# A change to a kernel

A Trainium2 kernel in raw Bass. Each change is traced through the code before it is run; then its result is given, and at the end why.

## The inputs

From the reference program:

~~~python
D_MODEL = 1024
BATCH = 1
SEQ = 256
DEPTH = 1
HEAD_DIM = 64
N_HEADS_FOX = 8
N_HEADS_MOBA = 8
FOX_WIDTH = N_HEADS_FOX * HEAD_DIM
MOBA_WIDTH = N_HEADS_MOBA * HEAD_DIM
MIX_WIDTH = FOX_WIDTH + MOBA_WIDTH
IN_WIDTH = 3 * FOX_WIDTH + 3 * MOBA_WIDTH + N_HEADS_FOX
Q_BLOCK = 128
MOBA_BLOCK = 256
MOBA_TOPK = 3
MOBA_Q_CHUNK = 64
NUM_BUCKETS = 32
MAX_DISTANCE = 128
N_EXPERTS = 32
TOP_K = 4
D_EXPERT = D_MODEL
SWIGLU_LIMIT = 7.0
SWIGLU_ALPHA = 1.702
EXPERT_ROW_BLOCK = 128
RMS_EPS = 1e-6
D_FF = 2816
F_GROUPS = 4
F_GROUP_CH = 128
F_WIDTH = F_GROUPS * F_GROUP_CH
DA_HEADS = 4
DA_HEAD_DIM = 64
DA_V_DIM = 2 * DA_HEAD_DIM
QK_WIDTH = DA_HEADS * 2 * DA_HEAD_DIM
V_WIDTH = DA_HEADS * DA_V_DIM
GATE_WIDTH = 2 * D_MODEL
IN_WIDTH_2 = F_WIDTH + 2 * QK_WIDTH + V_WIDTH + GATE_WIDTH
REL_BUCKETS = 32
REL_MAX_DIST = 128
NORM_EPS = 1e-6
SUBLN_EPS = 1e-5
_drawn_inputs = setup_inputs
def setup_inputs(seed=0):
    out = dict(first_inputs(seed))
    for name, value in second_inputs(seed + 1).items():
        if name != "x":
            out[name + "_2"] = value
    return out
def setup_inputs(seed=0):
    import zlib
    import numpy as np
    out = dict(_drawn_inputs(seed))
    spreads = {}
    factors = {'g_post_ffn': 3.39,
     'b_router': 2.841,
     'b_gate_up': 8.0,
     'b_down': 8.0,
     'ffn1_norm_2': 6.884,
     'mix_norm_2': 4.402,
     'lambda_q2_2': 37.52,
     'lambda_k2_2': 200.0,
     'subln_g_2': 179.325,
     'ffn2_norm_2': 29.562,
     'final_norm_2': 22.516,
     'rel_bias_2': 7.101,
     'lambda_k1_2': 4.118}
    for name, (base, spread) in spreads.items():
        noise = np.random.default_rng([zlib.crc32(name.encode()), seed]).standard_normal(out[name].shape)
        drawn = base * np.exp(spread * noise) if base else spread * noise
        out[name] = jnp.asarray(drawn.astype(out[name].dtype))
    for name, factor in factors.items():
        out[name] = (out[name] * factor).astype(out[name].dtype)
    return out
~~~

## The kernel

This version passes the check below. Parts that the changes do not touch are left out, as marked.

~~~python
import math
from contextlib import ExitStack
import concourse.bass as bass
import numpy as np
from concourse import mybir
F32 = mybir.dt.float32
I32 = mybir.dt.int32
U32 = mybir.dt.uint32
ALU = mybir.AluOpType
ACT = mybir.ActivationFunctionType
AX = mybir.AxisListType.X
P = 128
T = 256
TT = T // P
D = 1024
KT = D // P
HALF = 512
# ... lines 18 to 21 left out
CH = 32
NCH = T // CH
QUARTERS = P // CH
QC = D // QUARTERS
GR = P
NGR = T // GR
DFF = 2816
FT = DFF // P
# ... lines 30 to 32 left out
SLAB = KT * D
# ... lines 34 to 37 left out
R_C, R_GPM, R_GPF, R_F1, R_MN, R_F2, R_ADA, R_SUB, R_END = 0, 8, 16, 24, 32, 40, 48, 96, 97
# ... lines 39 to 45 left out
    for tt in range(TT):
# ... lines 47 to 59 left out
def two_blocks(nc, a, const1, const2, out):
    with ExitStack() as ctx:
# ... lines 62 to 64 left out
        def sem(name):
            if name not in sems:
                sems[name] = ctx.enter_context(nc.semaphore(name))
            return sems[name]
        PS = ctx.enter_context(nc.psum_tensor("PS", [P, 8, HALF], F32))
        ring = sb("ring", SLOTS * SLAB)
        X = sb("X", TT * D)[:, :].rearrange("p (t d) -> p t d", t=TT)
        XNf = sb("XN", TT * D)
        XN = XNf[:, :].rearrange("p (t d) -> p t d", t=TT)
# ... lines 74 to 81 left out
        VC = sb("veccols", 104)
        AB = sb("adacols", 32)
        ST = sb("stats", 96)
# ... lines 85 to 99 left out
        GGF = area(2048, D)
        GGM = area(3072, D)
# ... lines 102 to 104 left out
        V = [area(8192, TT, HALF), area(9216, TT, HALF)]
# ... lines 106 to 114 left out
        MR = [area(10240, D, parts=1), HTf[0:1, 0:D]]
        GB = HTf[0:64, D:2 * D].rearrange("p (a b) -> p a b", a=2)
# ... lines 117 to 121 left out
        MIXT = XNf[:, :].rearrange("p (k t) -> p k t", k=KT)
        YS = area(3072, NGR, D)
        GA = [area(5120 + QC * c, QC) for c in range(NCH)]
        HIDT = [area(5120 + QC * c, 2, P) for c in range(NCH)]
        BGU = area(7168, 2 * D)
# ... lines 127 to 137 left out
        BDN = area(4096, D, parts=NE)
# ... lines 139 to 150 left out
        FNR = area(3072, D)
        SGB = area(4096, KT, 2, T)
        QT2, KT2, V2 = area(8192, 4, T), area(9216, 4, T), area(10240, TT, HALF)
# ... lines 154 to 156 left out
        U2 = XNf[:, 0:1024].rearrange("p (t n) -> p t n", t=TT)
        GF = [XNf[:, 1024:1536], XNf[:, 1536:2048]]
        PA, PB = area(11264, TT, T), area(11776, TT, T)
        PT2 = area(12288, TT, T)
        ON = XNf[:, 0:1024].rearrange("p (t h v) -> p t h v", t=TT, h=4)
        OT = XNf[:, 1024:2048].rearrange("p (h t) -> p h t", h=4)
        MT = HT
        LAMR = area(12800, 4, DH, parts=1)
        MG = area(3072, HALF)
# ... lines 166 to 175 left out
        for part, g in enumerate(ADA):
            sources[g] = rows(a["w_ada"][0], 0, KT, part * D, D)
        for j, g in enumerate(WIN):
            sources[g] = rows(a["w_in"][0], 0, KT, j * D, D)
        sources[WOUT] = rows(a["w_out"][0], 0, KT, 0, D)
        for base, n in ((FF1, "ffn1"), (FF2, "ffn2")):
            for j in range(3):
                w = min(D, DFF - j * D)
                sources[base + 2 * j] = rows(a[n + "_wg_2"][0], 0, KT, j * D, w)
                sources[base + 2 * j + 1] = rows(a[n + "_wu_2"][0], 0, KT, j * D, w)
                sources[base + 6 + j] = rows(a[n + "_wd_2"][0], j * KT, w // P, 0, D)
        for j in range(4):
            sources[WIN2 + j] = rows(a["w_in_2"][0], 0, KT, j * D, D)
        sources[WFA] = rows(a["w_fourier_out_2"][0], 0, 4, 0, D)
        sources[WFA + 1] = rows(a["w_attn_out_2"][0], 0, 4, 0, D)
        sources[WOUT2] = rows(a["w_out_2"][0], 0, KT, 0, D)
        units = []
        made = {"A": 0, "D": 0}
        def unit(kind, slab, n0, eng, op, dst, tt=0, gate_tile=None, gate=0, guard=0):
# ... lines 195 to 198 left out
        def mark():
            return len(units), made["A"], made["D"]
# ... lines 201 to 207 left out
        q_units(WIN[0], 0, QT[0], "scale")
        q_units(WIN[0], HALF, KTT[0], "copy")
        v_units(WIN[1], 0, V[0])
        q_units(WIN[1], HALF, QT[1], "scale")
        q_units(WIN[2], 0, KTT[1], "copy")
        v_units(WIN[2], HALF, V[1])
        m1 = mark()
        def ffn_units(base):
            used = [0] * KT
            for j in range(3):
                n = min(KT, FT - j * KT)
                gates = [unit("T", base + 2 * j, t * P, "A", "silu", GS[:, t, :], guard=used[t]) for t in range(n)]
                for t in range(n):
                    used[t] = unit("T", base + 2 * j + 1, t * P, "D", "mul", HID[:, j * KT + t, :],
# ... lines 222 to 225 left out
        q_units(WIN2, HALF, QT2, "scale")
        q_units(WIN2 + 1, 0, KT2, "copy")
        v_units(WIN2 + 1, HALF, V2)
# ... lines 229 to 239 left out
        release[WOUT] = (sem("wo_mm"), 1)
        for b, base in enumerate((FF1, FF2)):
            for j in range(3):
                release[base + 6 + j] = (sem("down_mm"), 3 * b + j + 1)
        release[WFA] = release[WFA + 1] = (sem("branches_mm"), KT)
        release[WOUT2] = (sem("wo_mm"), 2)
# ... lines 246 to 249 left out
        def before(e, c=0):
# ... lines 251 to 260 left out
        def steps(eng, count, body, counted, n, size, value):
            body(0)
            def level(c):
                if c == n:
                    return
                with eng.If(count > size * c):
# ... lines 267 to 273 left out
        def chunks(eng, count, e, body, counted):
            steps(eng, count, body, counted, NCH, CH, lambda c: done(e, c))
        def groups(eng, count, e, body, counted):
            steps(eng, count, body, counted, NGR, GR, lambda g: g_done(e, g))
# ... lines 278 to 282 left out
        def _(sp):
            def expert_source(m, e):
# ... lines 285 to 287 left out
                return w[:, :, (m % 3) * D:(m % 3 + 1) * D]
            def load(g):
                if g >= SLOTS:
                    if MOE0 <= g - SLOTS < FF1:
                        m = g - SLOTS - MOE0
                        sp.wait_ge(expert_mm[m % 3], done(m // 3))
                    else:
                        sp.wait_ge(*release[g - SLOTS])
# ... lines 296 to 298 left out
                sp.dma_start(dst, src).then_inc(slot_full[g % SLOTS], 16)
            def small(dst, src, s):
                sp.dma_start(dst, src).then_inc(sem(s), 16)
            with nc.allow_non_contiguous_dma(reason="a few small vectors"):
                small(VROWS[R_C:R_C + 8], a["c"].rearrange("o (k p) -> (o k) p", p=P), "vec_in")
                for r, n in ((R_GPM, "g_pre_mix"), (R_GPF, "g_pre_ffn"), (R_F1, "ffn1_norm_2"), (R_MN, "mix_norm_2"),
                             (R_F2, "ffn2_norm_2"), (R_ADA, "b_ada"), (R_SUB, "subln_g_2")):
# ... lines 306 to 308 left out
                small(X, a["x"][0].rearrange("(t p) d -> p t d", p=P), "x_in")
# ... lines 310 to 313 left out
                sp.wait_ge(*release[WOUT])
# ... lines 315 to 322 left out
            with sp.Fori(0, NE // 4 - 1) as i:
                for j in range(12):
                    sp.wait_ge(expert_mm[j % 3], i * (4 * NCH) + done(j // 3))
                    g = MOE0 + SLOTS + j
                    m = SLOTS + j
                    e = i * 4 + m // 3
                    sp.dma_start(slab_view(g), expert_source(m, e)).then_inc(slot_full[g % SLOTS], 16)
            for g in range(MOE0 + 3 * NE - 8, N_SLABS):
                if g == FF1 + 8 + SLOTS:
                    sp.wait_ge(*release[g - SLOTS])
                    sp.dma_start(CS, const2[:, 0:4 * T].rearrange("p (t n) -> p t n", t=TT)).then_inc(sem("four_in"), 16)
                    sp.dma_start(CC, const2[:, 4 * T:5 * T].rearrange("p (a b) -> p a b", a=2)).then_inc(sem("four_in"), 16)
# ... lines 335 to 343 stand in the diff
                with nc.allow_non_contiguous_dma(reason="a few small vectors"):
                    pool.dma_start(dst, src).then_inc(sem(s), 16)
            load(MASK, const1[:, C_MASK:C_MASK + P], "mask_in")
            load(FLIP, const1[:, C_FLIP:C_FLIP + P], "mask_in")
            load(WF, a["w_in"][0][:, 3 * D:3 * D + 8].rearrange("(k p) n -> p k n", p=P), "wf_in")
            load(BROW, a["b_forget"], "wf_in")
            load(VALS[:, :].rearrange("p (o n) -> p o n", o=1),
                 bass.AP(tensor=a["rel_bias_2"].tensor, offset=a["rel_bias_2"].offset, ap=[[0, P], [P, 1], [1, P]]),
                 "vals_in")
            pool.wait_ge(sem("trow_ready"), 1)
# ... lines 354 to 357 left out
            for n, (part, g) in enumerate(((2, "g_post_mix"), (5, "g_post_ffn"))):
# ... lines 359 to 363 left out
                for h in range(2):
                    load(GB[32 * h:32 * h + 1, 0, :], a["b_ada"][:, part * D + h * HALF:part * D + (h + 1) * HALF], "gb_in")
                    load(GB[32 * h:32 * h + 1, 1, :], a[g][:, h * HALF:(h + 1) * HALF], "gb_in")
            pool.wait_ge(sem("wo_mm"), 1)
# ... lines 368 to 371 left out
            def link(ins):
                step[0] += 1
                ins.then_inc(sem("pool_step"), 1)
                pool.wait_ge(sem("pool_step"), step[0])
            pool.wait_ge(sem("pos_parts"), 1)
            for tt in range(TT):
                link(pool.tensor_scalar(REL[:, tt, :], POS_HF[:, 0:T], POS_HF[:, T + tt:T + tt + 1], 65536.0,
                                        ALU.subtract, ALU.mult))
            link(pool.tensor_copy(BK[:, 0, :], POS_LF[:, 0:T]))
            for tt in (1, 0):
                link(pool.tensor_scalar(BK[:, tt, :], BK[:, 0, :], POS_LF[:, T + tt:T + tt + 1], None, ALU.subtract))
            link(pool.tensor_tensor(REL, REL, BK, ALU.add))
            link(pool.tensor_scalar(BK, REL, 0.0, 16.0, ALU.is_gt, ALU.mult))
            link(pool.tensor_scalar(RTMP, BK, 0.125, -1.0, ALU.mult, ALU.add))
            link(pool.tensor_tensor(REL, REL, RTMP, ALU.mult))
            for step_at in TWO_SIDED:
# ... lines 388 to 394 stand in the diff
        def _(act):
            def load(dst, src, s):
                act.dma_start(dst, src).then_inc(sem(s), 16)
            load(IOTA[:, :], const1[:, C_IOTA:C_IOTA + P], "tri_in")
            load(TRI, const1[:, C_TRI:C_TRI + 2 * T].rearrange("p (t n) -> p t n", t=TT), "tri_in")
            def f(out_, in_, func=ACT.Copy, **kw):
                return nc.scalar.activation(out_, in_, func, **kw)
            def copy_units(u0, u1):
                for u in units[u0:u1]:
                    if u["eng"] != "A":
                        continue
                    src = PS[:, u["i"] % 4, 0:(T if u["kind"] == "T" else HALF)]
                    act.wait_ge(sem("unit_mm"), u["i"] + 1)
                    if u["guard"]:
                        act.wait_ge(sem("unit_D"), u["guard"])
                    if u["op"] == "scale":
                        ins = nc.scalar.mul(u["dst"], src, DH ** -0.5)
# ... lines 412 to 426 stand in the diff
                    act.wait_ge(sem("norm_turned"), KT // 2 * k + kt // 2 + 1)
                    src = PS[:, kt // 2, (kt % 2) * T:(kt % 2 + 1) * T]
                    if n == 0 and bias is not None:
                        act.wait_ge(sem("ada_cols"), 2 * (k + 1))
                    if bias is None:
                        ins = f(HT[:, kt, :], src, scale=scale[:, kt:kt + 1])
                    else:
                        ins = f(HT[:, kt, :], src, ACT.Identity, scale=scale[:, kt:kt + 1], bias=bias[:, kt:kt + 1])
                    ins.then_inc(sem("ht_A"), 1)
            def post_norm(k):
# ... lines 437 to 447 stand in the diff
            act.wait_ge(sem("forget_one"), 1)
            f(FEX[:, 0, :], FEX[:, 2, :], ACT.Ln).then_inc(sem("forget_ln"), 1)
            for t in range(NHEAD + 1):
                if t < NHEAD:
                    act.wait_ge(sem("att_max"), t + 1)
                    if t >= 2:
                        act.wait_ge(sem("att_turned"), t - 1)
                    b = t % 2
                    f(PR[b][:, 0:P], PS[:, b, 0:P], ACT.Exp, bias=ST[:, 16 + 2 * b:17 + 2 * b],
                      accum_out=ST[:, 20 + 2 * b:21 + 2 * b])
                    f(PR[b][:, P:3 * P], PS[:, b, P:3 * P], ACT.Exp, bias=ST[:, 17 + 2 * b:18 + 2 * b],
                      accum_out=ST[:, 21 + 2 * b:22 + 2 * b]).then_inc(sem("att_exp"), 1)
                if t >= 1:
                    h = t - 1
                    act.wait_ge(sem("att_turned"), h + 1)
                    if h >= 2:
                        act.wait_ge(sem("att_mixed"), h - 1)
# ... lines 465 to 471 stand in the diff
                  accum_out=RT[:, tt, 25:26]).then_inc(sem("router_exp"), 1)
            for h in range(2):
                act.wait_ge(sem("htok_mm"), 3 + h)
                f(XN[:, 1, h * HALF:(h + 1) * HALF], PS[:, 2 + h, :]).then_inc(sem("htok_A"), 1)
            for s in ("sig", "xt_sb", "hidt_sb", "sgt_sb", "y_A"):
                act.sem_inc(sem(s), 1)
            act.wait_ge(sem("routed"), 1)
            def gathered(e):
                def body(g):
                    act.wait_ge(sem("xt_mm"), g_done(e, g))
# ... lines 482 to 485 left out
            with act.Fori(0, NE // 4) as i:
                for q in range(4):
                    e = i * 4 + q
                    n = act.value_load(CNT[0:1, bass.ds(e, 1)], min_val=0, max_val=T)
                    def gate(c):
                        act.wait_ge(sem("gate_min"), done(e, c))
                        act.wait_ge(sem("gated"), before(e, c))
                        f(SIG, GC, ACT.Sigmoid, scale=1.702).then_inc(sem("sig"), 1)
# ... lines 494 to 501 left out
                    groups(act, n, e, selections, [sem("sgt_sb")])
                    def turn(c):
                        act.wait_ge(sem("hidt_mm"), done(e, c))
                        f(HIDT[c], PS[:, 2 + c % 2, 0:2 * P].rearrange("p (k j) -> p k j", k=2)).then_inc(sem("hidt_sb"), 1)
                    chunks(act, n, e, turn, [sem("hidt_sb")])
                    def result(c):
                        act.wait_ge(sem("expert_down_mm"), done(e, c))
                        for t in (2, 3):
                            ins = f(result_tile(c, t), PS[CH * t:CH * (t + 1), c % 2, 0:QC])
                        ins.then_inc(sem("y_A"), 1)
                    act.wait_ge(sem("y_zero"), 1)
# ... lines 513 to 521 stand in the diff
            for g in range(4):
                act.wait_ge(sem("four_mm"), g + 1)
                f(YT[:, g, :], PS[:, 6 + g % 2, 0:T]).then_inc(sem("four_sb"), 1)
            for t in range(8 + 1):
                if t < 8:
                    b = t % 2
                    act.wait_ge(sem("diff_max"), t + 1)
                    if t >= 2:
                        act.wait_ge(sem("diff_turned"), t - 1)
                    else:
                        act.wait_ge(sem("four_sb"), 4)
                        act.wait_ge(sem("four_mm"), 4)
                    for c in range(2):
                        ins = f((PA, PB)[b][:, c, :], PS[:, 2 * b + c, 0:T], ACT.Exp,
                                bias=ST[:, 28 + 2 * b + c:29 + 2 * b + c],
                                accum_out=ST[:, 32 + 2 * b + c:33 + 2 * b + c])
                    ins.then_inc(sem("diff_exp"), 1)
                if 1 <= t < 9:
                    s = t - 1
                    act.wait_ge(sem("diff_turned"), s + 1)
                    if s >= 2:
                        act.wait_ge(sem("diff_mixed"), s - 1)
                    f(PT2[:, s % 2, :], PS[:, 6 + s % 2, 0:T]).then_inc(sem("diff_turned_sb"), 1)
            act.wait_ge(sem("diff_mixed"), 8)
            for s in range(8):
                f(area(11264 + s * P, P), PS[:, 4 + s // 4, (s % 4) * P:(s % 4 + 1) * P], ACT.Square,
                  accum_out=ST[:, 40 + s:41 + s]).then_inc(sem("sub_ssq"), 1)
            act.wait_ge(sem("sub_ms"), 1)
# ... lines 550 to 558 stand in the diff
            def unit_products(u0, u1):
                for u in units[u0:u1]:
                    if u["i"] >= 4:
                        prev = units[u["i"] - 4]
                        pe.wait_ge(sem("unit_" + prev["eng"]), prev["ordinal"])
                    if units[u["i"] - 1]["slab"] != u["slab"] or u["i"] == u0:
                        slab_wait(pe, u["slab"])
                    w, bank = slab_view(u["slab"]), PS[:, u["i"] % 4, :]
                    for k in range(KT):
                        if u["kind"] == "T":
                            ins = mm(bank[:, 0:T], w[:, k, u["n0"]:u["n0"] + P], HT[:, k, :], start=k == 0, stop=k == KT - 1)
                        else:
                            ins = mm(bank, HT[:, k, u["tt"] * P:(u["tt"] + 1) * P], w[:, k, u["n0"]:u["n0"] + HALF],
# ... lines 572 to 584 stand in the diff
                w = slab_view(g)
                for tt in range(TT):
                    for h in range(2):
                        for k in range(nk):
# ... lines 589 to 594 stand in the diff
                if part:
                    pe.wait_ge(sem("ada_row"), part)
                w = slab_view(ADA[part])
                for k in range(KT):
                    for h in range(2):
                        ins = mm(PS[32 * h:32 * h + 1, 6, :], COND[:, k:k + 1], w[:, k, h * HALF:(h + 1) * HALF],
                                 start=k == 0, stop=k == KT - 1)
                ins.then_inc(sem("ada_rows_mm"), 1)
            def ada_cols(part):
                pe.wait_ge(sem("ada_row"), part + 1)
                if part == 3:
# ... lines 606 to 612 left out
            def ada_spread(part, h):
# ... lines 614 to 618 left out
                mm(PS[:, 7, :], ones[0:1, :], MR[1][:, h * HALF:(h + 1) * HALF], start=True,
# ... lines 620 to 634 left out
            norm(0)
# ... lines 636 to 697 left out
            by_token(MIXT, WOUT, KT, True, True, sem("wo_mm"))
            norm(1)
# ... lines 700 to 722 left out
            for tt in range(TT):
                for h in range(2):
                    ins = mm(PS[:, 4 + 2 * tt + h, :], GTT[:, tt * P:(tt + 1) * P], BDN[:, h * HALF:(h + 1) * HALF],
# ... lines 726 to 731 left out
            def gather(e):
                def body(g):
# ... lines 734 to 736 left out
                    for k in range(KT):
                        for tt in range(TT):
                            ins = mm(PS[:, k // 4, (k % 4) * GR:(k % 4 + 1) * GR], XN[:, tt, k * P:(k + 1) * P],
# ... lines 740 to 742 left out
            def quarters(bank, lhs, w, bias=None):
                if bias is not None:
                    col0, selector = bias
# ... lines 746 to 748 left out
                for k in range(KT):
                    for t in range(QUARTERS):
                        ins = mm(PS[CH * t:CH * (t + 1), bank, 0:QC], lhs(k), w[:, k, t * QC:(t + 1) * QC],
                                 start=bias is None and k == 0, stop=k == KT - 1)
# ... lines 753 to 760 left out
            with pe.Fori(0, NE // 4) as i:
                for q in range(4):
# ... lines 763 to 777 left out
                    def up(c):
                        if c >= 2:
                            pe.wait_ge(sem("up_clip"), done(e, c - 2))
                        quarters(2 + c % 2, slots(c), slab_view(MOE0 + 3 * q + 1), (D, ESEL[q % 2])).then_inc(sem("up_mm"), 1)
# ... lines 782 to 814 left out
                    def combine(g):
                        last = GR // CH * (g + 1) - 1
                        pe.wait_ge(sem("sgt_sb"), g_done(e, g))
                        pe.wait_ge(sem("y_D"), done(e, last))
                        pe.wait_ge(sem("y_A"), done(e, last))
                        for tt in range(TT):
                            for h in range(2):
                                ins = mm(PS[:, 4 + 2 * tt + h, :], SGT[g][:, tt * P:(tt + 1) * P],
                                         YS[:, g, h * HALF:(h + 1) * HALF], start=False, stop=False, skip_group_check=True)
                        ins.then_inc(sem("combined"), 1)
                    groups(pe, n, e, combine, [sem("combined")])
            def down_products(b, base, u1):
                for j in range(3):
                    nk = min(KT, FT - KT * j)
                    last = units[u1 - 1]["ordinal"] - (FT - KT * j - nk)
                    pe.wait_ge(sem("unit_D"), last)
                    slab_wait(pe, base + 6 + j)
                    by_token(HID[:, KT * j:KT * j + nk, :], base + 6 + j, nk, j == 0, j == 2, sem("down_mm"))
            norm(2)
            unit_products(m1[0], m2[0])
            down_products(0, FF1, m2[0])
            norm(3)
# ... lines 837 to 858 left out
            for t in range(8 + 2):
# ... lines 860 to 869 left out
                if t >= 2:
                    s = t - 2
                    pe.wait_ge(sem("diff_turned_sb"), s + 1)
                    for kt in range(2):
                        ins = mm(PS[:, 4 + s % 2, (s // 2) * P:(s // 2 + 1) * P], PT2[:, s % 2, kt * P:(kt + 1) * P],
                                 V2[:, kt, (s // 2) * P:(s // 2 + 1) * P], start=kt == 0, stop=kt == 1)
                    ins.then_inc(sem("diff_mixed"), 1)
                if 1 <= t < 9:
# ... lines 878 to 881 left out
                    for kt in range(2):
                        ins = nc.tensor.transpose(PS[:, 6 + s % 2, kt * P:(kt + 1) * P],
                                                  (PA, PB)[s % 2][:, 0, kt * P:(kt + 1) * P], ident)
# ... lines 885 to 907 left out
            by_token(MT, WOUT2, KT, True, True, sem("wo_mm"))
            norm(4)
# ... lines 910 to 912 left out
        def _(dve):
            v = nc.vector
            step = [0]
            def link(ins):
                step[0] += 1
                ins.then_inc(sem("dve_step"), 1)
                dve.wait_ge(sem("dve_step"), step[0])
            def stt(out_, in0, scalar, in1, op0, op1):
                return v.scalar_tensor_tensor(out=out_, in0=in0, scalar=scalar, in1=in1, op0=op0, op1=op1)
            def copy_units(u0, u1):
                for u in units[u0:u1]:
                    if u["eng"] != "D":
                        continue
                    src = PS[:, u["i"] % 4, 0:(T if u["kind"] == "T" else HALF)]
                    dve.wait_ge(sem("unit_mm"), u["i"] + 1)
                    if u["op"] == "scale":
                        ins = v.tensor_scalar(u["dst"], src, DH ** -0.5, None, ALU.mult)
                    elif u["op"] == "mul":
                        dve.wait_ge(sem("unit_A"), u["gate"])
                        ins = v.tensor_tensor(u["dst"], src, u["gate_tile"], ALU.mult)
# ... lines 933 to 946 stand in the diff
                        ada_row(part, None)
                        ada_cols(part)
                if k < 2:
                    dve.wait_ge(sem("ada_cols"), 2 * (k + 1))
                for kt in (0, 1, 4, 5):
                    dve.wait_ge(sem("norm_turned"), KT // 2 * k + kt // 2 + 1)
                    src = PS[:, kt // 2, (kt % 2) * T:(kt % 2 + 1) * T]
                    if bias is None:
                        ins = v.tensor_scalar(HT[:, kt, :], src, scale[:, kt:kt + 1], None, ALU.mult)
                    else:
# ... lines 957 to 982 stand in the diff
                    r = MR[part > 1][:, h * HALF:(h + 1) * HALF]
                    src = PS[32 * h:32 * h + 1, 6, :]
                    if gb is None:
                        ins = v.tensor_copy(r, src)
                    else:
                        dve.wait_ge(sem("gb_in"), gb)
                        b, g = (GB[32 * h:32 * h + 1, n, :] for n in range(2))
                        link(v.tensor_tensor(b, src, b, ALU.add))
                        ins = v.tensor_tensor(r, b, g, ALU.mult)
                ins.then_inc(sem("ada_row"), 1)
            def ada_cols(part):
                n = {0: 1, 1: 2, 3: 3, 4: 4}[part]
                dve.wait_ge(sem("ada_cols_mm"), n)
                bias = VC[:, R_ADA + 8 * part:R_ADA + 8 * part + 8]
                dst = AB[:, 8 * (n - 1):8 * n]
                ins = v.tensor_tensor(dst, PS[:, 7, 0:8], bias, ALU.add)
                if part in (1, 4):
                    link(ins)
                    g = VC[:, R_GPM:R_GPM + 8] if part == 1 else VC[:, R_GPF:R_GPF + 8]
                    ins = stt(dst, dst, 1.0, g, ALU.add, ALU.mult)
                ins.then_inc(sem("ada_cols"), 1)
            def gg_half(part, h):
                dve.wait_ge(sem("spread_mm"), 1 + h + (2 if part == 5 else 0))
                gg = GGM if part == 2 else GGF
                v.tensor_copy(gg[:, h * HALF:(h + 1) * HALF], PS[:, 7, :]).then_inc(sem("gg_half"), 1)
            v.memset(ones, 1.0).then_inc(sem("ones"), 1)
            dve.wait_ge(sem("vec_mm"), 1)
            v.tensor_copy(VC[:, 0:R_END], PS[:, 7, 0:R_END]).then_inc(sem("veccols"), 1)
# ... lines 1011 to 1015 left out
            link(v.tensor_scalar(ST[:, 73:74], VC[:, R_SUB:R_SUB + 1], 1.0 - LAMBDA_INIT, None, ALU.mult))
            dve.wait_ge(sem("cond_sig"), 1)
            v.tensor_tensor(COND[:, :], COND[:, :], VC[:, 0:8], ALU.mult).then_inc(sem("cond"), 1)
            norm(0, AB[:, 8:16], AB[:, 0:8])
# ... lines 1020 to 1022 left out
            stt(FEX[:, 0, :], PS[:, 7, 0:16], 0.0, FEX[:, 1, :], ALU.max, ALU.subtract).then_inc(sem("forget_abs"), 1)
            dve.wait_ge(sem("forget_exp"), 1)
            v.tensor_scalar(FEX[:, 2, :], FEX[:, 2, :], 1.0, None, ALU.add).then_inc(sem("forget_one"), 1)
# ... lines 1026 to 1032 left out
            for t in range(NHEAD + 2):
# ... lines 1034 to 1043 left out
                if 1 <= t <= NHEAD:
# ... lines 1045 to 1048 left out
                    link(v.reciprocal(r, ST[:, 20 + 2 * b:22 + 2 * b]))
# ... lines 1050 to 1058 left out
            norm(1, AB[:, 24:32], AB[:, 16:24])
# ... lines 1060 to 1062 left out
            for tt in range(TT):
# ... lines 1064 to 1069 left out
                link(v.reciprocal(r[:, 26:27], r[:, 25:26]))
                link(v.tensor_scalar(r[:, 20:24], r[:, 16:20], r[:, 26:27], None, ALU.mult))
                for k in range(TOPK):
# ... lines 1073 to 1076 left out
                    else:
                        link(stt(MK[:, tt, :], IOTA[:, 0:NE], ix, MK[:, tt, :], ALU.is_equal, ALU.add))
                        link(v.tensor_scalar(r[:, 32:64], IOTA[:, 0:NE], ix, g, ALU.is_equal, ALU.mult))
                        link(v.tensor_tensor(GT[:, tt, 0:NE], GT[:, tt, 0:NE], r[:, 32:64], ALU.add))
# ... lines 1081 to 1083 left out
            for h in range(2):
                dve.wait_ge(sem("htok_mm"), 1 + h)
                v.tensor_copy(XN[:, 0, h * HALF:(h + 1) * HALF], PS[:, h, :]).then_inc(sem("htok_D"), 1)
# ... lines 1087 to 1089 left out
            link(stt(POS[:, 0, :, 0:NE], rank, 999.0, MK, ALU.add, ALU.mult))
            link(v.tensor_scalar(POS[:, 0, :, 0:NE], POS[:, 0, :, 0:NE], -1000.0, None, ALU.add))
            for g in range(1, NGR):
                v.tensor_scalar(POS[:, g, :, 0:NE], POS[:, 0, :, 0:NE], -float(GR * g), None, ALU.add)
# ... lines 1094 to 1103 left out
            dve.wait_ge(sem("routed"), 1)
            def select(e):
                def body(g):
                    for tt in range(TT):
                        ins = v.tensor_scalar(SEL[g][:, tt, :], IOTA[:, 0:GR], POS[:, g, tt, bass.ds(e, 1)], None,
                                              ALU.is_equal)
                    ins.then_inc(sem("sel"), 1)
                return body
            n0 = dve.value_load(CNT[0:1, 0:1], min_val=0, max_val=T)
            groups(dve, n0, 0, select(0), [sem("sel")])
            v.tensor_scalar(ESEL[0], ones[:, 0:CH], ident[:, 0:1], None, ALU.mult).then_inc(sem("esel"), 1)
# ... lines 1115 to 1121 stand in the diff
                    n = dve.value_load(CNT[0:1, bass.ds(e, 1)], min_val=0, max_val=T)
                    dve.wait_ge(sem("expert_down_mm"), before(e))
                    def gate(c):
                        dve.wait_ge(sem("gate_mm"), done(e, c))
                        dve.wait_ge(sem("sig"), before(e, c))
                        dve.wait_ge(sem("gated"), before(e, c))
                        v.tensor_scalar(GC, PS[:, c % 2, 0:QC], 7.0, None, ALU.min).then_inc(sem("gate_min"), 1)
                        dve.wait_ge(sem("sig"), done(e, c))
                        dve.wait_ge(sem("gate_min"), done(e, c))
                        v.tensor_tensor(GA[c], GC, SIG, ALU.mult).then_inc(sem("gated"), 1)
                    chunks(dve, n, e, gate, [sem("gate_min"), sem("gated")])
# ... lines 1133 to 1145 left out
                    def up(c):
                        dve.wait_ge(sem("up_mm"), done(e, c))
                        dve.wait_ge(sem("hid"), before(e, c))
                        v.tensor_scalar(UC, PS[:, 2 + c % 2, 0:QC], 7.0, -7.0, ALU.min, ALU.max).then_inc(sem("up_clip"), 1)
                        dve.wait_ge(sem("up_clip"), done(e, c))
                        dve.wait_ge(sem("gated"), done(e, c))
                        stt(GA[c], UC, 1.0, GA[c], ALU.add, ALU.mult).then_inc(sem("hid"), 1)
                    chunks(dve, n, e, up, [sem("up_clip"), sem("hid")])
                    dve.wait_ge(sem("combined"), g_before(e))
                    def result(c):
                        dve.wait_ge(sem("expert_down_mm"), done(e, c))
                        for t in (0, 1):
# ... lines 1158 to 1163 stand in the diff
                    dve.wait_ge(sem("bias2"), e * 2 + 2)
                    for h in range(4):
                        acc = BIAS2[:, h, :, :].rearrange("p a b -> p (a b)")
                        ins = stt(acc, BKM, VALS[:, bass.ds(e * 4 + h, 1)], acc, ALU.mult, ALU.add)
                    ins.then_inc(sem("bias2"), 1)
# ... lines 1169 to 1177 stand in the diff
                link(v.tensor_tensor(LAMR[:, 2 * j, :], LAMR[:, 2 * j, :], LAMR[:, 2 * j + 1, :], ALU.mult))
                ins = v.tensor_reduce(ST[0:1, 74 + j:75 + j], LAMR[:, 2 * j, :], AX, ALU.add)
            ins.then_inc(sem("lam_dots"), 1)
            dve.wait_ge(sem("lam_exp"), 1)
            link(v.tensor_tensor(ST[0:1, 78:79], ST[0:1, 76:77], ST[0:1, 77:78], ALU.subtract))
            v.tensor_scalar(ST[0:1, 79:80], ST[0:1, 78:79], -1.0, -LAMBDA_INIT, ALU.mult, ALU.add).then_inc(sem("lam_row"), 1)
            for g in range(4):
                dve.wait_ge(sem("four_pos_mm"), g + 1)
                if g >= 2:
                    dve.wait_ge(sem("four_mm"), g - 1)
                v.tensor_copy(GF[g % 2], PS[:, 4 + g % 2, :]).then_inc(sem("four_pos_sb"), 1)
            dve.wait_ge(sem("lam_mm"), 1)
            link(v.tensor_copy(ST[:, 72:73], PS[:, 7, 0:1]))
            for t in range(8 + 1):
# ... lines 1192 to 1197 left out
                if t >= 1:
# ... lines 1199 to 1201 left out
                    link(v.reciprocal(r, ST[:, 32 + 2 * (s % 2):34 + 2 * (s % 2)]))
                    link(v.tensor_scalar(pr[:, 1, :], pr[:, 1, :], r[:, 1:2], ST[:, 72:73], ALU.mult, ALU.mult))
                    stt(pr[:, 0, :], pr[:, 0, :], r[:, 0:1], pr[:, 1, :], ALU.mult, ALU.add).then_inc(sem("diff_norm"), 1)
            dve.wait_ge(sem("sub_ssq"), 8)
            v.tensor_scalar(ST[:, 48:56], ST[:, 40:48], 1.0 / P, 1e-5, ALU.mult, ALU.add).then_inc(sem("sub_ms"), 1)
            dve.wait_ge(sem("sub_root"), 1)
            link(v.reciprocal(ST[:, 64:72], ST[:, 56:64]))
            for qt in range(TT):
                for h in range(4):
                    ins = v.tensor_scalar(ON[:, qt, h, :], PS[:, 4 + qt, h * P:(h + 1) * P],
                                          ST[:, 64 + 4 * qt + h:65 + 4 * qt + h], None, ALU.mult)
                ins.then_inc(sem("sub_norm"), 1)
            dve.wait_ge(sem("sub_turned"), 1)
            v.tensor_scalar(OT[:, 0:2, :], PS[:, 0, :].rearrange("p (h t) -> p h t", h=2), ST[:, 73:74], None,
                            ALU.mult).then_inc(sem("sub_sb_D"), 1)
            for j in range(KT):
                dve.wait_ge(sem("branches_mm"), j + 1)
                if j:
# ... lines 1220 to 1234 stand in the diff
         "rel_bias_2", "ffn1_norm_2", "ffn1_wg_2", "ffn1_wu_2", "ffn1_wd_2", "mix_norm_2", "w_in_2", "lambda_q1_2",
         "lambda_k1_2", "lambda_q2_2", "lambda_k2_2", "subln_g_2", "w_fourier_out_2", "w_attn_out_2", "w_out_2",
         "ffn2_norm_2", "ffn2_wg_2", "ffn2_wu_2", "ffn2_wd_2", "final_norm_2"]
def kernel(**inputs):
    import concourse.bacc as bacc
    from concourse.bass_utils import run_bass_kernel_spmd
    nc = bacc.Bacc("TRN2", target_bir_lowering=False, num_devices=1)
    arrays = {n: np.ascontiguousarray(inputs[n]) for n in NAMES}
    arrays["tables"], arrays["fourier_tables"] = tables()
    aps = {n: nc.dram_tensor("in_" + n, x.shape, mybir.dt.from_np(x.dtype), kind="ExternalInput").ap()
           for n, x in arrays.items()}
    out = nc.dram_tensor("out", (1, T, D), F32, kind="ExternalOutput").ap()
# ... lines 1247 to 1249 left out
~~~

## The check

Each version is built for the chip and then run in the instruction-level simulator with its race detector on. The run must end, and the outputs must be finite and agree with the reference within bounds. A version can fail by a data race, a semaphore race, a deadlock, NaN or inf, wrong values, a read of memory that it has not written, or a refusal by the build. The simulator fills memory that was never written with NaN and refuses most reads of bytes that still belong to an earlier tile. The race detector takes semaphore waits and drains, with what follows from them, as order. Queue order serves between TensorE's matmuls and transposes, except in the row-tile case below; on another engine it does not order a compute instruction's write after an earlier compute instruction's read, whatever the distance. It also counts as data races, when nothing orders them, two engines on one PSUM bank and 32-partition quadrant, reads included; two matmuls from different row tiles of one tiling mode into one bank and quadrant; and two Pool instructions in which different Q7 cores both read or both write the same 16 partitions, the cores being counted from each operand's start partition. A wait on an engine's compute instruction covers its earlier compute instructions. Most reads of SBUF or PSUM bytes last written under another tensor's name are refused, padding included.

## Change 1, to the kernel above

~~~diff
--- before.py
+++ after.py
@@ -335,9 +335,10 @@
                     for j, n in enumerate(("lambda_q1_2", "lambda_k1_2", "lambda_q2_2", "lambda_k2_2")):
                         sp.dma_start(LAMR[:, j, :], a[n]).then_inc(sem("lam_in"), 16)
                 load(g)
-            sp.wait_ge(sem("result_ready"), 2)
-            sp.dma_start(out[0].rearrange("(t p) d -> p t d", p=P), XN).then_inc(sem("stored"), 16)
-            sp.wait_ge(sem("stored"), 16)
+            for tt in range(TT):
+                sp.wait_ge(sem("result_ready"), tt + 1)
+                sp.dma_start(out[0, tt * P:(tt + 1) * P, :], XN[:, tt, :]).then_inc(sem("stored"), 16)
+            sp.wait_ge(sem("stored"), 16 * TT)
         @block.gpsimd
         def _(pool):
             def load(dst, src, s):
@@ -388,7 +389,7 @@
                 link(pool.tensor_scalar(RTMP, REL, float(step_at), None, ALU.is_ge))
                 link(pool.tensor_tensor(BK, BK, RTMP, ALU.add))
             pool.memset(BIAS2, 0.0).then_inc(sem("buckets_ready"), 1)
-            pool.wait_ge(sem("x_ver"), 4)
+            pool.wait_ge(sem("x_ver"), 4 * TT)
             load(FNR, bass.AP(tensor=a["final_norm_2"].tensor, offset=a["final_norm_2"].offset, ap=[[0, P], [1, D]]),
                  "fnr_in")
         @block.scalar
@@ -412,15 +413,15 @@
                     else:
                         ins = f(u["dst"], src, {"copy": ACT.Copy, "silu": ACT.Silu, "sigmoid": ACT.Sigmoid}[u["op"]])
                     ins.then_inc(sem("unit_A"), 1)
-            def norm(k, version, scale, bias):
-                if version:
-                    act.wait_ge(sem("x_ver"), version)
-                else:
-                    act.wait_ge(sem("x_in"), 16)
+            def norm(k, scale, bias):
                 for tt in range(TT):
+                    if k:
+                        act.wait_ge(sem("x_ver"), TT * (k - 1) + tt + 1)
+                    else:
+                        act.wait_ge(sem("x_in"), 16)
                     f(XN[:, tt, :], X[:, tt, :], ACT.Square, accum_out=ST[:, tt:tt + 1]).then_inc(sem("norm_ssq"), 1)
-                act.wait_ge(sem("norm_ms"), k + 1)
-                f(ST[:, 4:6], ST[:, 2:4], ACT.Sqrt).then_inc(sem("norm_root"), 1)
+                    act.wait_ge(sem("norm_ms"), TT * k + tt + 1)
+                    f(ST[:, 4 + tt:5 + tt], ST[:, 2 + tt:3 + tt], ACT.Sqrt).then_inc(sem("norm_root"), 1)
                 if scale is None:
                     return
                 for n, kt in enumerate((2, 3, 6, 7)):
@@ -437,11 +438,12 @@
                 for b in range(4):
                     f(XNf[:, b * HALF:(b + 1) * HALF], PS[:, 4 + b, :], ACT.Square,
                       accum_out=ST[:, 8 + b:9 + b]).then_inc(sem("post_ssq"), 1)
-                act.wait_ge(sem("post_ms"), k + 1)
-                f(ST[:, 14:16], ST[:, 12:14], ACT.Sqrt).then_inc(sem("post_root"), 1)
+                for tt in range(TT):
+                    act.wait_ge(sem("post_ms"), TT * k + tt + 1)
+                    f(ST[:, 14 + tt:15 + tt], ST[:, 12 + tt:13 + tt], ACT.Sqrt).then_inc(sem("post_root"), 1)
             act.wait_ge(sem("veccols"), 1)
             f(COND[:, :], VC[:, 0:8], ACT.Sigmoid).then_inc(sem("cond_sig"), 1)
-            norm(0, 0, AB[:, 8:16], AB[:, 0:8])
+            norm(0, AB[:, 8:16], AB[:, 0:8])
             copy_units(m0[0], m1[0])
             act.wait_ge(sem("forget_abs"), 1)
             f(FEX[:, 2, :], FEX[:, 0, :], ACT.Exp, scale=-1.0).then_inc(sem("forget_exp"), 1)
@@ -465,7 +467,7 @@
                     f(PRT[h % 2], PS[:, 2 + h % 2, 0:3 * P]).then_inc(sem("att_turned_sb"), 1)
             act.wait_ge(sem("wo_mm"), 1)
             post_norm(0)
-            norm(1, 1, AB[:, 24:32], AB[:, 16:24])
+            norm(1, AB[:, 24:32], AB[:, 16:24])
             for tt in range(TT):
                 act.wait_ge(sem("router_max"), tt + 1)
                 f(RT[:, tt, 16:20], RT[:, tt, 0:4], ACT.Exp, bias=RT[:, tt, 24:25],
@@ -513,9 +515,9 @@
                     chunks(act, n, e, result, [sem("y_A")])
             act.wait_ge(sem("combined"), g_done(NE - 1))
             post_norm(1)
-            norm(2, 2, VC[:, R_F1:R_F1 + 8], None)
+            norm(2, VC[:, R_F1:R_F1 + 8], None)
             copy_units(m1[0], m2[0])
-            norm(3, 3, VC[:, R_MN:R_MN + 8], None)
+            norm(3, VC[:, R_MN:R_MN + 8], None)
             copy_units(m2[0], m3[0])
             act.wait_ge(sem("lam_dots"), 1)
             f(ST[0:1, 76:78], ST[0:1, 74:76], ACT.Exp).then_inc(sem("lam_exp"), 1)
@@ -550,9 +552,9 @@
             f(ST[:, 56:64], ST[:, 48:56], ACT.Sqrt).then_inc(sem("sub_root"), 1)
             act.wait_ge(sem("sub_turned"), 2)
             f(OT[:, 2:4, :], PS[:, 1, :].rearrange("p (h t) -> p h t", h=2), scale=ST[:, 73:74]).then_inc(sem("sub_sb"), 1)
-            norm(4, 4, VC[:, R_F2:R_F2 + 8], None)
+            norm(4, VC[:, R_F2:R_F2 + 8], None)
             copy_units(m3[0], m4[0])
-            norm(5, 5, None, None)
+            norm(5, None, None)
         @block.tensor
         def _(pe):
             mm = nc.tensor.matmul
@@ -572,13 +574,13 @@
                                      start=k == 0, stop=k == KT - 1)
                     ins.then_inc(sem("unit_mm"), 1)
             def norm(k):
-                pe.wait_ge(sem("xn"), 2 * (k + 1))
-                for kt in range(KT):
-                    for tt in range(TT):
+                for tt in range(TT):
+                    pe.wait_ge(sem("xn"), TT * k + tt + 1)
+                    for kt in range(KT):
                         o = (kt % 2) * T + tt * P
                         ins = nc.tensor.transpose(PS[:, kt // 2, o:o + P], XN[:, tt, kt * P:(kt + 1) * P], ident)
-                    if kt % 2:
-                        ins.then_inc(sem("norm_turned"), 1)
+                        if tt == 1 and kt % 2:
+                            ins.then_inc(sem("norm_turned"), 1)
                 pe.wait_ge(sem("ht_A"), 4 * (k + 1))
                 pe.wait_ge(sem("ht_D"), 4 * (k + 1))
             def by_token(lhs, g, nk, first, last, s):
@@ -589,6 +591,8 @@
                             ins = mm(PS[:, 4 + 2 * tt + h, :], lhs[:, k, tt * P:(tt + 1) * P],
                                      w[:, k, h * HALF:(h + 1) * HALF], start=first and k == 0, stop=last and k == nk - 1,
                                      skip_group_check=True)
+                    if last and tt == 0:
+                        ins.then_inc(sem("first_rows_mm"), 1)
                 ins.then_inc(s, 1)
             def ada_rows(part):
                 slab_wait(pe, ADA[part])
@@ -933,14 +937,17 @@
                     else:
                         ins = v.tensor_copy(u["dst"], src)
                     ins.then_inc(sem("unit_D"), 1)
-            def row_scale(k):
-                dve.wait_ge(sem("norm_ssq"), 2 * (k + 1))
-                v.tensor_scalar(ST[:, 2:4], ST[:, 0:2], 1.0 / D, 1e-6, ALU.mult, ALU.add).then_inc(sem("norm_ms"), 1)
-                dve.wait_ge(sem("norm_root"), k + 1)
-                link(v.reciprocal(ST[:, 6:8], ST[:, 4:6]))
-            def norm(k, scale, bias):
-                row_scale(k)
+            def row_scale(k, tt):
+                n = TT * k + tt + 1
+                dve.wait_ge(sem("norm_ssq"), n)
+                v.tensor_scalar(ST[:, 2 + tt:3 + tt], ST[:, tt:tt + 1], 1.0 / D, 1e-6, ALU.mult, ALU.add).then_inc(sem("norm_ms"), 1)
+                dve.wait_ge(sem("norm_root"), n)
+                link(v.reciprocal(ST[:, 6 + tt:7 + tt], ST[:, 4 + tt:5 + tt]))
+            def norm(k, scale, bias, add=None):
                 for tt in range(TT):
+                    if add is not None:
+                        add(tt)
+                    row_scale(k, tt)
                     v.tensor_scalar(XN[:, tt, :], X[:, tt, :], ST[:, 6 + tt:7 + tt], None, ALU.mult).then_inc(sem("xn"), 1)
                 if k == 0:
                     for part in range(2):
@@ -957,26 +964,29 @@
                         ins = v.tensor_scalar(HT[:, kt, :], src, scale[:, kt:kt + 1], bias[:, kt:kt + 1], ALU.mult, ALU.add)
                     ins.then_inc(sem("ht_D"), 1)
             def post_norm(k, gg):
-                dve.wait_ge(sem("post_ssq"), 4 * (k + 1))
-                q = ST[:, 8:12].rearrange("p (t h) -> p t h", t=TT)
-                link(v.tensor_tensor(ST[:, 12:14], q[:, :, 0], q[:, :, 1], ALU.add))
-                v.tensor_scalar(ST[:, 12:14], ST[:, 12:14], 1.0 / D, 1e-6, ALU.mult, ALU.add).then_inc(sem("post_ms"), 1)
-                dve.wait_ge(sem("post_root"), k + 1)
-                link(v.reciprocal(ST[:, 88:90], ST[:, 14:16]))
-                for b in range(4):
-                    tt, h = b // 2, b % 2
-                    ins = stt(XNf[:, b * HALF:(b + 1) * HALF], PS[:, 4 + b, :], ST[:, 88 + tt:89 + tt],
-                              gg[:, h * HALF:(h + 1) * HALF], ALU.mult, ALU.mult)
-                link(ins)
                 for tt in range(TT):
-                    ins = v.tensor_tensor(X[:, tt, :], X[:, tt, :], XN[:, tt, :], ALU.add)
-                ins.then_inc(sem("x_ver"), 1)
-            def add_result(weight):
-                for b in range(4):
-                    tt, h = b // 2, b % 2
-                    xs = X[:, tt, h * HALF:(h + 1) * HALF]
-                    ins = stt(xs, PS[:, 4 + b, :], weight, xs, ALU.mult, ALU.add)
-                ins.then_inc(sem("x_ver"), 1)
+                    m, r = ST[:, 12 + tt:13 + tt], ST[:, 88 + tt:89 + tt]
+                    dve.wait_ge(sem("post_ssq"), 4 * k + 2 * tt + 2)
+                    link(v.tensor_tensor(m, ST[:, 8 + 2 * tt:9 + 2 * tt], ST[:, 9 + 2 * tt:10 + 2 * tt], ALU.add))
+                    v.tensor_scalar(m, m, 1.0 / D, 1e-6, ALU.mult, ALU.add).then_inc(sem("post_ms"), 1)
+                    dve.wait_ge(sem("post_root"), TT * k + tt + 1)
+                    link(v.reciprocal(r, ST[:, 14 + tt:15 + tt]))
+                    for h in range(2):
+                        ins = stt(XN[:, tt, h * HALF:(h + 1) * HALF], PS[:, 4 + 2 * tt + h, :], r,
+                                  gg[:, h * HALF:(h + 1) * HALF], ALU.mult, ALU.mult)
+                    link(ins)
+                    v.tensor_tensor(X[:, tt, :], X[:, tt, :], XN[:, tt, :], ALU.add).then_inc(sem("x_ver"), 1)
+            def add_result(weight, n, whole, count):
+                def add(tt):
+                    if tt == 0:
+                        dve.wait_ge(sem("first_rows_mm"), n)
+                    else:
+                        dve.wait_ge(sem(whole), count)
+                    for h in range(2):
+                        xs = X[:, tt, h * HALF:(h + 1) * HALF]
+                        ins = stt(xs, PS[:, 4 + 2 * tt + h, :], weight, xs, ALU.mult, ALU.add)
+                    ins.then_inc(sem("x_ver"), 1)
+                return add
             def ada_row(part, gb):
                 dve.wait_ge(sem("ada_rows_mm"), part + 1)
                 for h in range(2):
@@ -1115,7 +1125,6 @@
             dve.wait_ge(sem("bias_out_mm"), 1)
             v.memset(YS, 0.0).then_inc(sem("y_zero"), 1)
             dve.wait_ge(sem("y_zero"), 1)
-            dve.wait_ge(sem("buckets_ready"), 1)
             with dve.Fori(0, NE // 4) as i:
                 for q in range(4):
                     e = i * 4 + q
@@ -1158,6 +1167,7 @@
                             ins = v.tensor_copy(result_tile(c, t), PS[CH * t:CH * (t + 1), c % 2, 0:QC])
                         ins.then_inc(sem("y_D"), 1)
                     chunks(dve, n, e, result, [sem("y_D")])
+                    dve.wait_ge(sem("buckets_ready"), 1)
                     dve.wait_ge(sem("bias2"), e * 2 + 1)
                     v.tensor_scalar(BKM, BK.rearrange("p a b -> p (a b)"), IOTA[:, bass.ds(e, 1)], None,
                                     ALU.is_equal).then_inc(sem("bias2"), 1)
@@ -1169,9 +1179,7 @@
             post_norm(1, GGF)
             norm(2, VC[:, R_F1:R_F1 + 8], None)
             copy_units(m1[0], m2[0])
-            dve.wait_ge(sem("down_mm"), 3)
-            add_result(0.5)
-            norm(3, VC[:, R_MN:R_MN + 8], None)
+            norm(3, VC[:, R_MN:R_MN + 8], None, add_result(0.5, 2, "down_mm", 3))
             copy_units(m2[0], m3[0])
             dve.wait_ge(sem("lam_in"), 64)
             for j in range(2):
@@ -1220,15 +1228,14 @@
                     dve.wait_ge(sem("merged"), j)
                 link(v.tensor_tensor(MG, PS[:, 4 + j % 4, :], SGB[:, j, :, :].rearrange("p a b -> p (a b)"), ALU.mult))
                 v.tensor_tensor(MT[:, j, :], MG[:, 0:T], MG[:, T:2 * T], ALU.add).then_inc(sem("merged"), 1)
-            dve.wait_ge(sem("wo_mm"), 2)
-            add_result(1.0)
-            norm(4, VC[:, R_F2:R_F2 + 8], None)
+            norm(4, VC[:, R_F2:R_F2 + 8], None, add_result(1.0, 3, "wo_mm", 2))
             copy_units(m3[0], m4[0])
-            dve.wait_ge(sem("down_mm"), 6)
-            add_result(0.5)
-            row_scale(5)
-            dve.wait_ge(sem("fnr_in"), 16)
+            add = add_result(0.5, 4, "down_mm", 6)
             for tt in range(TT):
+                add(tt)
+                row_scale(5, tt)
+                if tt == 0:
+                    dve.wait_ge(sem("fnr_in"), 16)
                 stt(XN[:, tt, :], X[:, tt, :], ST[:, 6 + tt:7 + tt], FNR, ALU.mult, ALU.mult).then_inc(sem("result_ready"), 1)
 NAMES = ["x", "c", "w_ada", "b_ada", "g_pre_mix", "g_post_mix", "w_in", "b_forget", "rel_bias", "w_out", "g_pre_ffn",
          "g_post_ffn", "w_router", "b_router", "w_gate_up", "b_gate_up", "w_down", "b_down", "positions_2",
~~~

### Trace

1. Hunks in order.
- SP tail: one store becomes two, on `result_ready` 1 and 2; `stored` waits for 32.
- Pool: the `FNR` load waits for `x_ver` 8 instead of 4.
- ACT `norm`: per-row-tile `x_ver`, `norm_ssq`, `norm_ms`, `norm_root`; ST columns 0 to 5.
- ACT `post_norm`: two one-column square roots, ST 12 to 15. The calls lose `version`.
- PE `norm`: tt becomes the outer loop; `xn` waited per tile; banks 0 to 3.
- PE `by_token`: new `first_rows_mm` after tt = 0 of a last pass.
- DVE `row_scale`, `norm`, `post_norm`, `add_result`: split by tt; banks 4 to 7, ST 0 to 15 and 88 to 89, X, XN.
- DVE expert loop: the `buckets_ready` wait moves from before the loop to just before `BKM`.
- DVE call sites: the adds go inside `norm` or the final loop.

2. SP tail. `result_ready` 1 follows the `stt` that writes `XN[:, 0, :]`, and 2 follows the one for `XN[:, 1, :]`. The first store reads half 0 while ACT squares and DVE write half 1, which are disjoint bytes. Two DMAs share `stored`, but the only wait is for 32, the full total. The Trainium skill's DMA page warns of intermediate values as proof of landing. Closed.

3. `x_ver` by count. `post_norm(0)` gives 1, 2; `post_norm(1)` 3, 4; the FF1 add 5, 6; the WOUT2 add 7, 8; the FF2 add 9, 10. ACT waits for `TT * (k - 1) + tt + 1`: k = 1 gives 1, 2; k = 3 gives 5, 6; k = 5 gives 9, 10. Pool's 8 is the end of the WOUT2 add, the event that 4 used to name. `FNR` at 3072 overlaps `MG`, whose last DVE reads come before that add. All agree.

4. `norm` handshake. For k = 3, tt = 0: DVE `add(0)` raises `x_ver` to 5. ACT squares and raises `norm_ssq` to 7. DVE waits for n = 7, writes ST 2 and raises `norm_ms` to 7. ACT writes ST 4 and raises `norm_root` to 7. DVE takes the linked reciprocal into ST 6 and writes XN half 0. The tt = 1 trip repeats this with 8. At k = 5 the values are 11 and 12, with two increments per norm over six norms. Each wait's producer lies earlier on the other queue, so no cycle forms.

5. Does `XN[:, tt, :]`, written by ACT's Square and then by DVE, race? DVE writes it after `norm_root`, a later ACT instruction, which covers the Square. The earlier write to X reaches DVE's own read through `x_ver`, ACT and `norm_root`. ST 6 of the previous norm was read before `xn`, PE waited on `xn`, and DVE later waits on PE. Closed.

6. `post_norm`, k = 0. ACT does four Squares from banks 4 to 7, raising `post_ssq` to 4, then waits for `post_ms` 1. DVE at tt = 0 waits for 2, links the sum of ST 8 and 9, scales m in place and raises `post_ms` to 1. ACT gives `post_root` 1, and DVE links the reciprocal into ST 88. DVE's `stt` reads banks 4 and 5 after `post_root`, hence after all four Squares, so ACT and DVE never share a bank. At tt = 1: `post_ssq` 4, `post_ms` 2, `post_root` 2. For k = 1, `post_ssq` is 6 and 8, and `post_root` 3 and 4. The `stt` results are linked before the X add. ACT's next Square of XN half 0 waits for `x_ver` 1, raised by the add that read those bytes. Closed.

7. `first_rows_mm`. Passes with `last` true: WOUT is 1, FF1 j = 2 is 2, WOUT2 is 3, FF2 j = 2 is 4. The calls pass n = 2, 3 and 4. The marked instruction is tt = 0, h = 1, k = nk - 1, not the one that carries `s`, so no instruction bears two increments. Only PE raises it.

8. Early reading of PSUM. `add(0)` reads banks 4 and 5 while PE writes 6 and 7. The Trainium skill's PSUM page puts collisions at bank and quadrant, so different banks are clean. `add(1)` waits for `down_mm` 3 or 6, or `wo_mm` 2, so 6 and 7 are finished.

9. Can early XN writes strike bytes that PE is still reading for tt = 1? The FF passes read `HID`; the WOUT2 pass reads `MT = HT`; WOUT reads `MIXT`, which is XN, but its `post_norm` still waits for the full `wo_mm`. `OT` in XN was read by branch products earlier in PE order than `first_rows_mm` 3. HT is rewritten only after `norm_turned`, behind `by_token` on PE. The placement line of `HID` is left out; as an operand live beside `HT` through an FFN whose norm used XN, nothing printed puts it in XN. Closed on printed lines.

10. PE `norm`. At k = 3 PE waits for `xn` 7 and turns half 0 into banks 0 to 3, waits for 8, then turns half 1. `norm_turned` rises at tt = 1 with kt = 1, 3, 5, 7: four per norm, each after the last write of its bank. Are old readers of banks 0 to 3 finished at `xn` 7? That DVE instruction follows its own `copy_units`, and its `norm_root` wait covers ACT's. Meanwhile DVE reads only 6 and 7. The transposes use disjoint columns and accumulate nothing. At k = 0 the waits are 1 and 2, with `ada_row` still after both `xn` increments. Closed.

11. `buckets_ready`. The wait stays ahead of the first use of BK and BIAS2: `BKM` reads BK after it, and the BIAS2 update follows. Waiting again in each of 32 experts for a value that stays at 1 passes. Does the move lose anything? Pool's REL, RTMP, BK and BIAS2 work may now overlap gate, up, turn and result of expert 0, which write GA at 5120 to 7167, HIDT there, GC, SIG, UC and YS. The YS memset preceded the old wait already, and the unmoved PE and ACT gather was never held by it. The addresses of REL, RTMP, POS_HF, GC and UC are left out, so a shared area cannot be shown or excluded.

12. Final loop. `add(0)` waits for `first_rows_mm` 4, and `fnr_in` is awaited once before the first `stt`, serving both trips. Operands are 128-partition SBUF or one PSUM input, legal on DVE.

13. Weighing. Every count and order traced agrees. The riskiest visible new access is DVE's read of banks 4 and 5 during PE's second half, closed by `dve.wait_ge(sem("first_rows_mm"), n)`. The leftover doubt is Pool scratch beside the expert buffers, which would be a data race. The forecast is that the version passes.

Verdict before the run: it passes the check (chance of passing: 77 in 100).

### Result

The version passed the check.

## Why change 1 passed

A near version failed with a data race:

~~~text
RaceCondition: Single-core race (core 0)
WRITE(XN) without proper synchronization with prior op READ(XN) which is PE instruction #531, but this WRITE is only synchronized with PE instructions through #522.
Prior Instruction I-2765 :  PE Matmult out=[dt.float32@PS_set+3584:[[4096, 128], [1, 512]]] in=[dt.float32@ring_set+8704:[[32768, 128], [1, 512]], dt.float32@XN_set+128:[[2048, 128], [1, 128]]] start_tensor_calc=True stop_tensor_calc=False tile_size=(128, 128) tile_position=(0, 0) 
[cut]
~~~

From that version to this one:

~~~diff
--- before.py
+++ after.py
@@ -437,6 +437,4 @@
             def post_norm(k):
                 for b in range(4):
-                    if k == 0:
-                        act.wait_ge(sem("first_rows_mm") if b < 2 else sem("wo_mm"), 1)
                     f(XNf[:, b * HALF:(b + 1) * HALF], PS[:, 4 + b, :], ACT.Square,
                       accum_out=ST[:, 8 + b:9 + b]).then_inc(sem("post_ssq"), 1)
@@ -468,4 +466,5 @@
                         act.wait_ge(sem("att_mixed"), h - 1)
                     f(PRT[h % 2], PS[:, 2 + h % 2, 0:3 * P]).then_inc(sem("att_turned_sb"), 1)
+            act.wait_ge(sem("wo_mm"), 1)
             post_norm(0)
             norm(1, AB[:, 24:32], AB[:, 16:24])
~~~

The easiest place to break was the first `post_norm`. `MIXT` is a view of `XNf`, and `by_token(MIXT, WOUT, KT, True, True, sem("wo_mm"))` streams it for both row tiles: `lhs[:, k, tt * P:(tt + 1) * P]` at tt = 1 still reads columns spread over all of XN. The Squares in `post_norm` write XN as scratch output. So finishing the tt = 0 products frees banks 4 and 5 but not XN.

The passing version keeps `act.wait_ge(sem("wo_mm"), 1)` before `post_norm(0)`, and that semaphore rises only on the last product. DVE follows through `post_ssq`.

The near version dropped that line and let the Squares with b < 2 start on `first_rows_mm`. Its message shows the result: a write of XN is ordered with PE only through #522, while PE #531 still reads `XN_set+128`, the tt = 1 columns of k = 0, into `PS_set+3584`, bank 7. The part of the message printed here does not name the writer; likely it is the first Square into `XNf`, the only one of the four whose columns, 0 to 511, include those. The rule comes from the checker's message: a write needs an order after an earlier read by another engine.

The later adds may use `first_rows_mm` because their left operands are `HID` and `MT`, and `MT = HT`.

The trace in hindsight. Step 9 decided it: "WOUT reads `MIXT`, which is XN, but its `post_norm` still waits for the full `wo_mm`" is exactly the pair that the near version broke. Step 6 traces the counts of `post_norm` without that wait. Among the places that rested on left-out lines were two: the address of `HID` in step 9, inferred from its use, and the Pool scratch addresses in step 11. The pass settles both for the checker's run, as it does the doubt in step 13; neither is shown for a chip. The counts of `x_ver`, `norm_ssq`, `post_ssq` and `first_rows_mm` recount as stated.

To carry over. When a full-result wait is split so that the first half's consumer starts early, check every buffer the consumer writes, scratch outputs included, against the operands that the producer's second half still reads, not only the PSUM banks.
